# A change to a kernel

A Trainium2 kernel in raw Bass. Each change is traced through the code before it is run; then its result is given, and at the end why.

## The inputs

From the reference program:

~~~python
D_MODEL = 1024
BATCH = 1
SEQ = 1024
DEPTH = 1
HEAD_DIM = 64
N_Q_HEADS = D_MODEL // HEAD_DIM
N_KV_HEADS = N_Q_HEADS // 4
GQA_GROUP = N_Q_HEADS // N_KV_HEADS
ATTN_WIDTH = N_Q_HEADS * HEAD_DIM
KV_WIDTH = N_KV_HEADS * HEAD_DIM
WINDOW = 128
BLOCK = 128
CONV_WIDTH = D_MODEL
CONV_K = 3
D_FF = -(-8 * D_MODEL // (3 * 256)) * 256
SPLIT_SIZES = (ATTN_WIDTH, KV_WIDTH, KV_WIDTH, CONV_WIDTH, CONV_WIDTH, CONV_WIDTH, D_MODEL, D_MODEL)
IN_WIDTH = sum(SPLIT_SIZES)
SPLIT_POINTS = np.cumsum(SPLIT_SIZES)[:-1].tolist()
ALPHA = (2.0 * DEPTH) ** 0.25
BETA = (8.0 * DEPTH) ** -0.25
LN_EPS = 1e-5
NEG_INF = -1e30
kernel_name = "hybrid_shortconv_swa_sink_alibi_deepnorm"
_drawn_inputs = setup_inputs
def setup_inputs(seed: int = 0) -> dict:
    key = jax.random.key(seed)
    ks = jax.random.split(key, 13)
    f32 = jnp.float32
    x = jax.random.normal(ks[0], (BATCH, SEQ, D_MODEL), f32)
    w_in = jax.random.normal(ks[1], (DEPTH, D_MODEL, IN_WIDTH), f32) * D_MODEL ** -0.5
    conv_w = jax.random.normal(ks[2], (DEPTH, CONV_K, CONV_WIDTH), f32) * CONV_K ** -0.5
    attn_sinks = jax.random.normal(ks[3], (DEPTH, N_Q_HEADS), f32) * 0.5
    w_out = jax.random.normal(ks[4], (DEPTH, D_MODEL, D_MODEL), f32) * (D_MODEL ** -0.5 * BETA)
    ln1_g = 1.0 + 0.02 * jax.random.normal(ks[5], (DEPTH, D_MODEL), f32)
    ln1_b = 0.02 * jax.random.normal(ks[6], (DEPTH, D_MODEL), f32)
    w_gate = jax.random.normal(ks[7], (DEPTH, D_MODEL, D_FF), f32) * D_MODEL ** -0.5
    w_up = jax.random.normal(ks[8], (DEPTH, D_MODEL, D_FF), f32) * D_MODEL ** -0.5
    w_down = jax.random.normal(ks[9], (DEPTH, D_FF, D_MODEL), f32) * (D_FF ** -0.5 * BETA)
    ln2_g = 1.0 + 0.02 * jax.random.normal(ks[10], (DEPTH, D_MODEL), f32)
    ln2_b = 0.02 * jax.random.normal(ks[11], (DEPTH, D_MODEL), f32)
    return {"x": x, "w_in": w_in, "conv_w": conv_w, "attn_sinks": attn_sinks, "w_out": w_out,
            "ln1_g": ln1_g, "ln1_b": ln1_b, "w_gate": w_gate, "w_up": w_up, "w_down": w_down,
            "ln2_g": ln2_g, "ln2_b": ln2_b}
def setup_inputs(seed=0):
    import zlib
    import numpy as np
    out = dict(_drawn_inputs(seed))
    spreads = {}
    factors = {'attn_sinks': 7.906, 'ln2_g': 2.923, 'ln2_b': 2.83}
    for name, (base, spread) in spreads.items():
        noise = np.random.default_rng([zlib.crc32(name.encode()), seed]).standard_normal(out[name].shape)
        drawn = base * np.exp(spread * noise) if base else spread * noise
        out[name] = __import__('jax').numpy.asarray(drawn.astype(out[name].dtype))
    for name, factor in factors.items():
        out[name] = (out[name] * factor).astype(out[name].dtype)
    return out
~~~

## The kernel

This version passes the check below. Parts that the changes do not touch are left out, as marked.

~~~python
from contextlib import ExitStack
import numpy as np
import concourse.bass as bass
from concourse import mybir
F32 = mybir.dt.float32
F32R = mybir.dt.float32r
ALU = mybir.AluOpType
ACT = mybir.ActivationFunctionType
AX_X = mybir.AxisListType.X
P = 128
D = 1024
S = 1024
DT = D // P
HALF = 512
HD = 64
NQ, NKV = 16, 4
G = NQ // NKV
NB = S // P
DFF = 2816
FT = DFF // P
NG = FT // 2
ALPHA = 2.0 ** 0.25
EPS = 1e-5
NEG = -1e30
SCALE = HD ** -0.5
COL_Q, COL_K, COL_V = 0, D, D + NKV * HD
COL_CB = COL_V + NKV * HD
COL_CC, COL_CH, COL_GC, COL_GA = (COL_CB + D * n for n in (1, 2, 3, 4))
PRO_TILES = 4
TILES = [("q", 0), ("q", 1), ("ga", 0), ("ga", 1)] + [(x, j) for j in (0, 1) for x in ("cc", "ch", "gc", "cb")]
NT = len(TILES)
IN_TILES = PRO_TILES + NKV * NT
OUT_TILES = 2 * DT
COLS = {"q": COL_Q, "ga": COL_GA, "cc": COL_CC, "ch": COL_CH, "cb": COL_CB, "gc": COL_GC}
def head_schedule():
    first = 4
    steps = []
    for u in range(2 * NT):
        v = u - first
        if v >= 2 and v % 2 == 0 and (v - 2) // 2 < NB:
            steps.append(("scores", (v - 2) // 2))
        steps.append(("unit", u))
        if v >= 3 and v % 2 == 1 and (v - 3) // 2 < NB:
            steps.append(("turn", (v - 3) // 2))
        if v >= 4 and v % 2 == 0 and (v - 4) // 2 < NB:
            steps.append(("values", (v - 4) // 2))
    return steps
STEPS = head_schedule()
SOFT = 8
def turned(n, kb):
    return 0 if n == 0 else 2 * n - 1 + kb
NTURN = 2 * NB - 1
def build(nc, x, w_in, conv_w, sinks, w_out, ln1_g, ln1_b, w_gate, w_up, w_down, ln2_g, ln2_b, out):
    ctx = ExitStack()
    with ctx:
        def sem(name):
            return ctx.enter_context(nc.semaphore(name))
        def sb(stack, name, shape, dt=F32):
            return stack.enter_context(nc.sbuf_tensor(name, shape, dt))
        act_hi = sb(ctx, "act_hi", [P, DT, S], F32R)
        act_lo = sb(ctx, "act_lo", [P, DT, S], F32R)
        res = sb(ctx, "res", [P, DT, S])
        raw = sb(ctx, "raw", [P, 2, DT, P])
        w_hi = sb(ctx, "w_hi", [P, 2, DT, P], F32R)
        w_lo = sb(ctx, "w_lo", [P, 2, DT, P], F32R)
        ident = sb(ctx, "ident", [P, P])
        mean_of = sb(ctx, "mean_of", [P, P])
        cw = sb(ctx, "cw", [P, DT, 3])
        snk = sb(ctx, "snk", [P, NQ])
        lng = sb(ctx, "lng", [P, DT])
        lnb = sb(ctx, "lnb", [P, DT])
        std = sb(ctx, "std", [P, NB // 2])
        inv = sb(ctx, "inv", [P, NB // 2])
        eps = sb(ctx, "eps", [P, 1])
        with ExitStack() as st:
            q_st = sb(st, "q_st", [P, G, S], F32R)
            pt_hi = sb(st, "pt_hi", [P, 2, G * P], F32R)
            pt_lo = sb(st, "pt_lo", [P, 2, G * P], F32R)
            prob = sb(st, "prob", [P, G, 2 * P])
            ks_hi = sb(st, "ks_hi", [P, S], F32R)
            ks_lo = sb(st, "ks_lo", [P, S], F32R)
            vs = sb(st, "vs", [P, NB, 2 * HD], F32R)
            bias = sb(st, "bias", [P, G, 2 * P])
            negdist = sb(st, "negdist", [P, 2 * P])
            mask = sb(st, "mask", [P, 2 * P])
            ccs = sb(st, "ccs", [P, S])
            tga = sb(st, "tga", [P, 2, S])
# ... lines 88 to 108 left out
        ln2_rows = sb(late, "ln2_rows", [P, 2, D])
        sb(late, "spare", [P, HALF])
        raw_b = sb(late, "raw_b", [P, 2, DT, P])
# ... lines 112 to 114 left out
                m_hi.append(sb(st, f"m_hi{h}", [P, DT, HALF], F32R))
                m_lo.append(sb(st, f"m_lo{h}", [P, DT, HALF], F32R))
        with ExitStack() as st:
            w_hi_b = sb(st, "w_hi_b", [P, 2, DT, P], F32R)
            w_lo_b = sb(st, "w_lo_b", [P, 2, DT, P], F32R)
            wd_hi = sb(st, "wd_hi", [P, 2, D], F32R)
            wd_lo = sb(st, "wd_lo", [P, 2, D], F32R)
            raw_d = sb(st, "raw_d", [P, 2, D])
            hid_hi = sb(st, "hid_hi", [P, 2, S], F32R)
            hid_lo = sb(st, "hid_lo", [P, 2, S], F32R)
            tanh_g = sb(st, "tanh_g", [P, 2, HALF])
            hid = sb(st, "hid", [P, 2, HALF])
        with ExitStack() as st:
            ost = sb(st, "ost", [P, 4, D])
            bn = sb(st, "bn", [P, 2, 2, 6])
            mv = sb(st, "mv", [P, 2, 2])
            neg_mean = sb(st, "neg_mean", [P, 2])
            std2 = sb(st, "std2", [P, 2])
            inv2 = sb(st, "inv2", [P, 2])
        ps = ctx.enter_context(nc.psum_tensor("ps", [P, 8, HALF], F32))
        SCORE, TURN, OUT = 3, 5, 7
        scores_ps = ps[:, SCORE:SCORE + 2, :].rearrange("p b (g k) -> p (b g) k", k=2 * P)
        x_in = [sem(f"x_in{i}") for i in range(NB)]
        params_in = sem("params_in")
        w_in_s = [sem(f"w_landed{i}") for i in range(2)]
        tables = sem("tables")
        x_turned, x_hi_s, x_lo_s = sem("x_turned"), sem("x_hi_done"), sem("x_lo_done")
        w_hi_s, w_lo_s = sem("w_hi_done"), sem("w_lo_done")
        unit_s = sem("unit_done")
        k_copied, v_copied, v_turned, v_kept = sem("k_copied"), sem("v_copied"), sem("v_turned"), sem("v_kept")
        prep_act, prep_dve = sem("head_prep_act"), sem("head_prep_dve")
# ... lines 146 to 153 left out
        out_s, res_s = sem("out_unit_done"), sem("res_tile_done")
        acc_s, cen_s, sq_s = sem("channel_sum_step"), sem("centred"), sem("squared")
        even_s, odd_s, stat_s = sem("even_squares_step"), sem("odd_squares_step"), sem("stat_done")
        std_s, inv_s, norm_s = sem("std_done"), sem("inverse_done"), sem("normalised")
        n_hi_s, n_lo_s, scaled_s = sem("norm_hi_done"), sem("norm_lo_done"), sem("residual_scaled")
        fw_in = [sem(f"ffn_w_landed{i}") for i in range(6)]
        fw_hi_s, fw_lo_s = sem("ffn_w_hi_done"), sem("ffn_w_lo_done")
        f_s, d_s = sem("gate_up_unit_done"), sem("down_unit_done")
        silu_s, hid_s, add_s = sem("silu_act_step"), sem("hidden_step"), sem("down_added")
        rows_in = sem("ln2_rows_in")
        ot_s, bn_s, std2_s, inv2_s = sem("rows_turned"), sem("row_stats_step"), sem("row_std_done"), sem("row_inverse_done")
        rcen_s, rgam_s, rout_s = sem("rows_centred"), sem("rows_scaled"), sem("rows_done")
        stored = [sem(f"stored{i}") for i in range(4)]
        block = ctx.enter_context(nc.Block())
        def half(h):
            return slice(h * HALF, (h + 1) * HALF)
        def blk(n):
            return slice(n * P, (n + 1) * P)
        def fp(ap):
            return ap.bitcast(F32)
        def unit_bank(u):
            return u % 3
        def consumed(k, u):
            kind, j = TILES[u // 2]
            h = u % 2
            if kind == "q":
                return q_lo_s, 8 * k + 4 * j + 2 * h + 2
            if kind == "ga":
                return ga_s, 4 * k + 2 * j + h + 1
            if kind == "cc":
                return cc_s, 4 * k + 2 * j + h + 1
            if kind == "gc":
                return gc_s, 4 * k + 2 * j + h + 1
            return conv_s, 24 * k + 12 * j + (4 * h + 1 if kind == "ch" else 11 + h)
        def ffn_raw(s):
            return raw_b[:, s] if s < 2 else raw[:, s - 2] if s < 4 else raw_d[:, s - 4]
        def ffn_hi(s):
            return w_hi_b[:, s] if s < 2 else w_hi[:, s - 2] if s < 4 else wd_hi[:, s - 4]
        def ffn_lo(s):
            return w_lo_b[:, s] if s < 2 else w_lo[:, s - 2] if s < 4 else wd_lo[:, s - 4]
        def out_slot(v):
            return 4 + v % 2 if v in (10, 11, 14, 15) else 2 + v % 2
        def out_slot_free(v):
            return v - 1 if v < 10 else DT if v < 12 else v - 3
        def out_hi(v):
            hi = ffn_hi(out_slot(v))
            return hi if v not in (10, 11, 14, 15) else hi.rearrange("p (t c) -> p t c", c=P)
        def out_lo(v):
            lo = ffn_lo(out_slot(v))
            return lo if v not in (10, 11, 14, 15) else lo.rearrange("p (t c) -> p t c", c=P)
        OB = 4
        MEAN, VAR, INV = 6, 7, 5
        ROW_BANKS = [0, 2, 0, 2, 4, 6, 0, 2]
        def row_banks(i):
            return ps[:, ROW_BANKS[i]:ROW_BANKS[i] + 2, :]
        @block.sync
        def _(sp):
            def load_w(tile_slot, w, col):
                src = w[0, :, bass.ds(col, P)].rearrange("(t p) c -> p t c", p=P)
                sp.dma_start(raw[:, tile_slot], src).then_inc(w_in_s[tile_slot], 16)
            for i in range(4):
                sp.dma_start(xs[:, i, :], x[0, blk(i), :]).then_inc(x_in[i], 16)
            load_w(0, w_in, COL_K)
            for i in range(4, NB):
                sp.dma_start(xs[:, i, :], x[0, blk(i), :]).then_inc(x_in[i], 16)
            load_w(1, w_in, COL_K + P)
            with nc.allow_non_contiguous_dma(reason="per-channel parameters, loaded once"):
                sp.dma_start(snk[:], sinks[0:1, :].partition_broadcast(P)).then_inc(params_in, 16)
                for t in range(3):
                    sp.dma_start(cw[:, :, t], conv_w[0, t].rearrange("(m p) -> p m", p=P)).then_inc(params_in, 16)
                for dst, src in ((lng, ln1_g), (lnb, ln1_b)):
                    sp.dma_start(dst[:], src[0].rearrange("(m p) -> p m", p=P)).then_inc(params_in, 16)
            for t in (2, 3):
                sp.wait_ge(w_lo_s, t - 1)
                load_w(t % 2, w_in, COL_V + P * (t - 2))
            with sp.Fori(0, NKV) as k:
                for i, (kind, j) in enumerate(TILES):
                    sp.wait_ge(w_lo_s, k * NT + (PRO_TILES + i - 1))
                    load_w(i % 2, w_in, k * (2 * P) + (COLS[kind] + P * j))
            def load_ffn(g, s):
                if s < 4:
                    w = (w_gate, w_up)[s % 2]
                    src = w[0, :, bass.ds(g * (2 * P) + P * (s // 2), P)].rearrange("(t p) c -> p t c", p=P)
                else:
                    src = w_down[0, bass.ds(g * (2 * P) + P * (s - 4), P), :]
                sp.dma_start(ffn_raw(s), src).then_inc(fw_in[s], 16)
            for v in range(OUT_TILES):
                sp.wait_ge(w_lo_s, IN_TILES + v - 1)
                load_w(v % 2, w_out, P * (v % DT))
                if v == DT:
                    sp.wait_ge(merge_s, 2 * NKV)
                    load_ffn(0, 0)
                    load_ffn(0, 1)
            for s in (2, 3):
                sp.wait_ge(w_lo_s, IN_TILES + OUT_TILES - 3 + s)
                load_ffn(0, s)
            sp.wait_ge(out_s, OUT_TILES)
            load_ffn(0, 4)
            load_ffn(0, 5)
            with sp.Fori(1, NG) as g:
                for s in range(6):
                    sp.wait_ge(fw_lo_s, g * 6 + (s - 5))
                    load_ffn(g, s)
            sp.wait_ge(scaled_s, 2 * DT)
            for n, row in enumerate((ln2_g, ln2_b)):
                sp.dma_start(ln2_rows[:, n, :], row[0:1, :].partition_broadcast(P)).then_inc(rows_in, 16)
            for i in range(NB):
                sp.wait_ge(rout_s, i + 1)
                sp.dma_start(out[0, blk(i), :], ost[:, i % 4, :]).then_inc(stored[i % 4], 16)
            for i in range(4):
                sp.wait_ge(stored[i], 16 * NB // 4)
        @block.gpsimd
        def _(pool):
            pool.memset(ident[:], 0.0).then_inc(tables, 1)
            pool.wait_ge(tables, 1)
            pool.affine_select(out=ident[:], in_=ident[:], compare_op=ALU.not_equal, fill=1.0, base=0,
                               pattern=[[-1, P]], channel_multiplier=1).then_inc(tables, 1)
            pool.memset(mean_of[:], 1.0 / D).then_inc(tables, 1)
            pool.memset(eps[:], EPS).then_inc(tables, 1)
            pool.memset(u_pad[:, 0:2], 0.0).then_inc(tables, 1)
            pool.iota(negdist[:], pattern=[[1, 2 * P]], base=-P, channel_multiplier=-1,
                      allow_small_or_imprecise_dtypes=True).then_inc(tables, 1)
            pool.memset(mask[:], 0.0).then_inc(tables, 1)
            pool.wait_ge(tables, 7)
# ... lines 278 to 284 left out
            def low_part(count, slot):
                pool.wait_ge(w_hi_s, count)
                pool.tensor_tensor(w_lo[:, slot], raw[:, slot], fp(w_hi[:, slot]), ALU.subtract).then_inc(w_lo_s, 1)
            for t in range(6):
                low_part(t + 1, t % 2)
            def merge(k, h):
                pool.wait_ge(conv_s, k * 24 + (23 + h))
                pool.wait_ge(o_s, k * (3 * NB) + (3 * NB // 2) * (h + 1))
                both = res[:, bass.ds(k * 2, 2), half(h)]
                pool.tensor_tensor(both, both, tga[:, :, half(h)], ALU.add).then_inc(merge_s, 1)
            with pool.Fori(0, NKV) as k:
                for i in range(NT):
# ... lines 297 to 300 left out
            def ffn_low_part(g, s):
                pool.wait_ge(fw_hi_s, g * 6 + (s + 1))
                pool.tensor_tensor(ffn_lo(s), ffn_raw(s), fp(ffn_hi(s)), ALU.subtract).then_inc(fw_lo_s, 1)
            def channel_sum(q, m):
                if m == 0:
                    return
                pool.wait_ge(res_s, OB + DT * q + m + 1)
                first = res[:, 0, half(q)] if m == 1 else acc[:]
                if m == 1:
                    if q:
                        pool.wait_ge(stat_s, 1)
                else:
                    pool.wait_ge(acc_s, 7 * q + m - 1)
                pool.tensor_tensor(acc[:], first, res[:, m, half(q)], ALU.add).then_inc(acc_s, 1)
            def even_squares(q):
                for m in (2, 4, 6):
                    pool.wait_ge(sq_s, 8 * q + m + 1)
                    if m > 2:
                        pool.wait_ge(even_s, 3 * q + m // 2 - 1)
                    pool.tensor_tensor(sq_acc[:, 0], sq_acc[:, 0], sq[:, 0], ALU.add).then_inc(even_s, 1)
            def out_low_part(v):
                pool.wait_ge(w_hi_s, IN_TILES + v + 1)
                pool.tensor_tensor(out_lo(v), raw[:, v % 2], fp(out_hi(v)), ALU.subtract).then_inc(w_lo_s, 1)
# ... lines 324 to 340 left out
            ffn_low_part(0, 2)
            channel_sum(1, 6)
            ffn_low_part(0, 3)
            channel_sum(1, 7)
            even_squares(1)
            ffn_low_part(0, 4)
            ffn_low_part(0, 5)
            with pool.Fori(1, NG) as g:
                for s in range(6):
                    ffn_low_part(g, s)
            pool.wait_ge(rows_in, 32)
            for i in range(NB):
                pool.wait_ge(rgam_s, i + 1)
                pool.tensor_tensor(ost[:, i % 4, :], ost[:, i % 4, :], ln2_rows[:, 1, :], ALU.add).then_inc(rout_s, 1)
        @block.scalar
        def _(act):
            def high_part(landed, slot, free, count):
                act.wait_ge(w_in_s[slot], landed)
                if free is not None:
                    act.wait_ge(free, count)
                act.activation(w_hi[:, slot], raw[:, slot], ACT.Copy).then_inc(w_hi_s, 1)
            def x_high(i):
                act.wait_ge(x_turned, i + 1)
                st, cg = i // 2, i % 2
                act.activation(act_hi[:, 4 * cg:4 * cg + 4, blk(st)],
                               ps[:, 4 + i % 4, :].rearrange("p (c s) -> p c s", c=4), ACT.Copy).then_inc(x_hi_s, 1)
# ... lines 367 to 372 left out
            for n in range(2 * PRO_TILES):
# ... lines 374 to 376 left out
                if t < 2:
                    act.wait_ge(x_lo_s, 16)
                    for e in range(2):
                        for to in range(2):
                            act.activation(res[to * HD:(to + 1) * HD, 2 * (2 * t + e), half(h)],
                                           bank[e * HD:(e + 1) * HD, :], ACT.Copy).then_inc(k_copied, 1)
                else:
                    i = n - 4
                    if i >= 2:
                        act.wait_ge(v_turned, i - 1)
                    act.activation(yc[:, half(i % 2)], bank, ACT.Copy).then_inc(v_copied, 1)
                if h == 1:
                    high_part(16 * ((t + 2) // 2 + 1), t % 2, unit_s, n + 1)
            act.wait_ge(v_kept, 8)
            with act.Fori(0, NKV) as k:
                act.activation(ks_hi[:], res[:, bass.ds(k * 2, 1), :].rearrange("p a s -> p (a s)"), ACT.Copy).then_inc(prep_act, 1)
                act.activation(vs[:, :, 0:HD],
                               res[:, bass.ds(k * 2 + 1, 1), 0:NB * HD].rearrange("p a (b d) -> p (a b) d", b=NB),
# ... lines 395 to 443 left out
            def ffn_high_part(g, s, free, count):
                act.wait_ge(fw_in[s], (g + 1) * 16)
                act.wait_ge(free, count)
                act.activation(ffn_hi(s), ffn_raw(s), ACT.Copy).then_inc(fw_hi_s, 1)
            def squares(q, ms=range(DT)):
                for m in ms:
                    act.wait_ge(cen_s, 8 * q + m + 1)
                    if m >= 2 and 3 * q + (m - 2) // 2:
                        act.wait_ge((even_s, odd_s)[m % 2], 3 * q + (m - 2) // 2)
                    dst = sq_acc[:, m] if m < 2 else sq[:, m % 2]
                    act.activation(dst, res[:, m, half(q)], ACT.Square).then_inc(sq_s, 1)
            def root(q):
                act.wait_ge(stat_s, 3 * q + 2)
                act.activation(std[:], ps[:, VAR, 0:4], ACT.Sqrt, bias=eps[:]).then_inc(std_s, 1)
            def norm_high(q, ms):
                for m in ms:
                    act.wait_ge(norm_s, 8 * q + m + 1)
                    act.activation(act_hi[:, m, half(q)], res[:, m, half(q)], ACT.Identity,
                                   bias=lnb[:, m:m + 1]).then_inc(n_hi_s, 1)
            def out_high_part(v):
                act.wait_ge(w_in_s[v % 2], 16 * ((IN_TILES + v) // 2 + 1))
                act.wait_ge(out_s, out_slot_free(v))
                act.activation(out_hi(v), raw[:, v % 2], ACT.Copy).then_inc(w_hi_s, 1)
# ... lines 467 to 481 left out
            ffn_high_part(0, 3, out_s, 14)
            def silu(g, h, t):
                act.wait_ge(f_s, g * 8 + (4 * h + 2 * t + 1))
                if h:
                    act.wait_ge(hid_s, g * 12 + (3 * t + 1))
                act.activation(tanh_g[:, t], ps[:, 2 * t, :], ACT.Tanh, scale=0.5).then_inc(silu_s, 1)
                act.wait_ge(hid_s, g * 12 + (6 * h + 3 * t + 2))
                act.activation(hid_hi[:, t, half(h)], hid[:, t], ACT.Copy, scale=0.5).then_inc(silu_s, 1)
            squares(1)
            silu(0, 0, 0)
# ... lines 492 to 494 left out
            ffn_high_part(0, 4, out_s, OUT_TILES)
            ffn_high_part(0, 5, out_s, OUT_TILES)
            with act.Fori(0, NG - 1) as g:
                silu(g, 1, 0)
                silu(g, 1, 1)
                for s in range(4):
                    ffn_high_part(g + 1, s, f_s, g * 8 + 8)
                for s in (4, 5):
                    ffn_high_part(g + 1, s, d_s, g * 16 + 16)
                act.wait_ge(hid_s, g * 12 + 12)
                silu(g + 1, 0, 0)
                silu(g + 1, 0, 1)
            silu(NG - 1, 1, 0)
            silu(NG - 1, 1, 1)
            def row_centre(i):
                act.wait_ge(bn_s, 4 * i + 3)
                act.activation(std2[:, i % 2:i % 2 + 1], mv[:, i % 2, 1:2], ACT.Sqrt, bias=eps[:]).then_inc(std2_s, 1)
                act.wait_ge(bn_s, 4 * i + 4)
                if i >= 4:
                    act.wait_ge(stored[i % 4], 16 * (i // 4))
                act.activation(ost[:, i % 4, :].rearrange("p (b s) -> p b s", b=2), row_banks(i), ACT.Identity,
                               bias=neg_mean[:, i % 2:i % 2 + 1]).then_inc(rcen_s, 1)
            for i in range(NB):
                row_centre(i)
        @block.vector
        def _(dve):
            dve.wait_ge(tables, 13)
            for i in range(16):
                dve.wait_ge(x_hi_s, i + 1)
                st, cg = i // 2, i % 2
                dst = (slice(None), slice(4 * cg, 4 * cg + 4), blk(st))
                dve.tensor_tensor(act_lo[dst], ps[:, 4 + i % 4, :].rearrange("p (c s) -> p c s", c=4),
                                  fp(act_hi[dst]), ALU.subtract).then_inc(x_lo_s, 1)
            for i in range(4):
                j, h = i // 2, i % 2
                dve.wait_ge(v_turned, i + 1)
# ... lines 531 to 535 left out
            with dve.Fori(0, NKV) as k:
                def prep_done(n):
                    dve.wait_ge(prep_dve, k * 9 + n)
# ... lines 539 to 545 left out
                for g in range(G):
                    dve.scalar_tensor_tensor(out=bias[:, g], in0=negdist[:], scalar=slope[:, g:g + 1], in1=mask[:],
                                             op0=ALU.mult, op1=ALU.add).then_inc(prep_dve, 1)
                prep_done(6)
                dve.tensor_scalar(slope[:], slope[:], 2.0 ** (-8.0 * G / NQ), None, ALU.mult).then_inc(prep_dve, 1)
                dve.tensor_copy(snkc[:], snk[:, bass.ds(k * G, G)]).then_inc(prep_dve, 1)
                dve.tensor_copy(cwc[:], cw[:, bass.ds(k * 2, 2), :]).then_inc(prep_dve, 1)
                prep_done(9)
                def conv_done(j, n):
                    if 12 * j + n:
                        dve.wait_ge(conv_s, k * 24 + (12 * j + n))
                def unit(n):
                    kind, j = TILES[n // 2]
                    h = n % 2
# ... lines 560 to 592 left out
                def soft_done(n, step):
                    if SOFT * n + step:
                        dve.wait_ge(soft_s, k * (SOFT * NB) + (SOFT * n + step))
# ... lines 596 to 608 left out
                def normalise(n):
                    lo = P if n == 0 else 0
                    dve.wait_ge(exp_s, k * (5 * NB) + (5 * n + 5))
                    dve.tensor_tensor(rden[:], rsum[:], sink_e[:], ALU.add).then_inc(soft_s, 1)
                    soft_done(n, 6)
                    dve.reciprocal(rden[:], rden[:]).then_inc(soft_s, 1)
                    soft_done(n, 7)
                    dve.tensor_tensor(prob[:, :, lo:], prob[:, :, lo:],
                                      rden[:].rearrange("p (g o) -> p g o", o=1).broadcast_to([P, G, 2 * P - lo]),
                                      ALU.mult).then_inc(soft_s, 1)
                def gate_attention(n):
                    def o_done(i):
                        if 3 * n + i:
                            dve.wait_ge(o_s, k * (3 * NB) + (3 * n + i))
# ... lines 623 to 648 left out
            def mixer_low(h, m):
                dve.wait_ge(m_hi_s, DT * h + m + 1)
                dve.scalar_tensor_tensor(out=m_lo[h][:, m], in0=res[:, m, half(h)], scalar=0.5,
                                         in1=fp(m_hi[h][:, m]), op0=ALU.mult, op1=ALU.subtract).then_inc(m_lo_s, 1)
            def x_sum(h, m):
                dve.wait_ge(m_lo_s, DT * h + m + 1)
                dve.tensor_tensor(res[:, m, half(h)], fp(act_hi[:, m, half(h)]), fp(act_lo[:, m, half(h)]),
                                  ALU.add).then_inc(xsum_s, 1)
            def centre(q):
                def odd_squares(m):
                    dve.wait_ge(sq_s, 8 * q + m + 1)
                    if m > 3:
                        dve.wait_ge(odd_s, 3 * q + m // 2 - 1)
                    dve.tensor_tensor(sq_acc[:, 1], sq_acc[:, 1], sq[:, 1], ALU.add).then_inc(odd_s, 1)
# ... lines 663 to 670 left out
            def invert(q):
                dve.wait_ge(std_s, q + 1)
                dve.reciprocal(inv[:], std[:]).then_inc(inv_s, 1)
            def norm_low(q, m):
                dve.wait_ge(n_hi_s, 8 * q + m + 1)
                dve.scalar_tensor_tensor(out=act_lo[:, m, half(q)], in0=res[:, m, half(q)], scalar=lnb[:, m:m + 1],
                                         in1=fp(act_hi[:, m, half(q)]), op0=ALU.add,
                                         op1=ALU.subtract).then_inc(n_lo_s, 1)
            def normalise_half(q, ms):
                dve.wait_ge(stat_s, 3 * q + 3)
                dve.wait_ge(sq_s, 8 * q + 8)
                for m in ms:
                    tile = res[:, m, half(q)]
                    dve.scalar_tensor_tensor(out=tile, in0=tile, scalar=lng[:, m:m + 1], in1=ps[:, INV, :],
                                             op0=ALU.mult, op1=ALU.mult).then_inc(norm_s, 1)
                    if m > ms[0]:
                        norm_low(q, m - 1)
                norm_low(q, ms[-1])
            def scale_residual(q):
                dve.wait_ge(n_lo_s, 8 * q + 8)
                for m in range(DT):
                    dve.tensor_scalar(res[:, m, half(q)], res[:, m, half(q)], lnb[:, m:m + 1], ALPHA,
                                      ALU.add, ALU.mult).then_inc(scaled_s, 1)
# ... lines 694 to 696 left out
            for v in range(OUT_TILES):
# ... lines 698 to 702 left out
                dve.scalar_tensor_tensor(out=res[:, m, half(h)], in0=res[:, m, half(h)], scalar=ALPHA,
                                         in1=ps[:, v % OB, :], op0=ALU.mult, op1=ALU.add).then_inc(res_s, 1)
                if h == 0:
                    mixer_low(1, m)
# ... lines 707 to 714 left out
                if v == DT + 6:
                    scale_residual(0)
            def hidden(g, h, t):
                dve.wait_ge(silu_s, g * 8 + (4 * h + 2 * t + 1))
                if h:
                    dve.wait_ge(hid_s, g * 12 + (3 * t + 3))
                dve.scalar_tensor_tensor(out=hid[:, t], in0=tanh_g[:, t], scalar=1.0, in1=ps[:, 2 * t, :],
                                         op0=ALU.add, op1=ALU.mult).then_inc(hid_s, 1)
                dve.wait_ge(f_s, g * 8 + (4 * h + 2 * t + 2))
                dve.wait_ge(hid_s, g * 12 + (6 * h + 3 * t + 1))
                dve.tensor_tensor(hid[:, t], hid[:, t], ps[:, 2 * t + 1, :], ALU.mult).then_inc(hid_s, 1)
                dve.wait_ge(silu_s, g * 8 + (4 * h + 2 * t + 2))
                dve.scalar_tensor_tensor(out=hid_lo[:, t, half(h)], in0=hid[:, t], scalar=0.5,
                                         in1=fp(hid_hi[:, t, half(h)]), op0=ALU.mult,
                                         op1=ALU.subtract).then_inc(hid_s, 1)
            dve.wait_ge(res_s, OB + OUT_TILES)
            centre(1)
# ... lines 732 to 736 left out
            dve.wait_ge(scaled_s, 2 * DT)
            def add_down(g, v):
                h, m = v // DT, v % DT
                dve.wait_ge(d_s, g * 16 + (v + 1))
                dve.tensor_tensor(res[:, m, half(h)], res[:, m, half(h)], ps[:, 4 + v % 4, :],
                                  ALU.add).then_inc(add_s, 1)
            with dve.Fori(0, NG - 1) as g:
                hidden(g, 1, 0)
                hidden(g, 1, 1)
                for v in range(2 * DT):
                    add_down(g, v)
                dve.wait_ge(add_s, g * 16 + 16)
                dve.wait_ge(hid_s, g * 12 + 12)
                hidden(g + 1, 0, 0)
                hidden(g + 1, 0, 1)
            hidden(NG - 1, 1, 0)
            hidden(NG - 1, 1, 1)
            def row_stats(i):
                k = i % 2
                dve.wait_ge(ot_s, i + 1)
                for b in range(2):
                    dve.bn_stats(bn[:, k, b], row_banks(i)[:, b]).then_inc(bn_s, 1)
                dve.wait_ge(bn_s, 4 * i + 2)
                dve.bn_aggr(mv[:, k], bn[:, k].rearrange("p b s -> p (b s)")).then_inc(bn_s, 1)
                dve.wait_ge(bn_s, 4 * i + 3)
                dve.tensor_scalar(neg_mean[:, k:k + 1], mv[:, k, 0:1], -1.0, None, ALU.mult).then_inc(bn_s, 1)
            def row_scale(i):
                k = i % 2
                dve.wait_ge(std2_s, i + 1)
                dve.reciprocal(inv2[:, k:k + 1], std2[:, k:k + 1]).then_inc(inv2_s, 1)
                dve.wait_ge(rcen_s, i + 1)
                dve.wait_ge(inv2_s, i + 1)
                dve.scalar_tensor_tensor(out=ost[:, i % 4, :], in0=ost[:, i % 4, :], scalar=inv2[:, k:k + 1],
                                         in1=ln2_rows[:, 0, :], op0=ALU.mult, op1=ALU.mult).then_inc(rgam_s, 1)
            dve.wait_ge(rows_in, 32)
            for v in range(DT + 1):
                add_down(NG - 1, v)
            add_down(NG - 1, 9)
            row_stats(0)
            add_down(NG - 1, 10)
            add_down(NG - 1, 11)
            row_stats(1)
            row_scale(0)
            for v in range(12, 14):
                add_down(NG - 1, v)
            row_scale(1)
            for v in range(14, 16):
                add_down(NG - 1, v)
            for i in range(2, NB):
                row_stats(i)
                if i > 2:
                    row_scale(i - 1)
            row_scale(NB - 1)
        @block.tensor
        def _(pe):
            def product(bank, w_h, w_l, a_hi, a_lo, tiles, ready=None):
                for t in range(tiles):
                    if ready is not None:
                        ready(t)
                    pe.matmul(bank, w_h(t), a_hi(t), start=(t == 0), stop=False)
                    pe.matmul(bank, w_h(t), a_lo(t), start=False, stop=False)
                    last = pe.matmul(bank, w_l(t), a_hi(t), start=False, stop=(t == tiles - 1))
                return last
            def project(slot, h, bank, ready=None):
                return product(ps[:, bank, :], lambda t: w_hi[:, slot, t], lambda t: w_lo[:, slot, t],
                               lambda t: act_hi[:, t, half(h)], lambda t: act_lo[:, t, half(h)], DT, ready)
            pe.wait_ge(tables, 2)
            def turn_x(i):
                st, cg = i // 2, i % 2
                pe.wait_ge(x_in[st], 16)
                if i >= 4:
                    pe.wait_ge(x_lo_s, i - 3)
                for c in range(4):
                    last = pe.transpose(ps[:, 4 + i % 4, blk(c)], xs[:, st, blk(4 * cg + c)], ident[:])
                last.then_inc(x_turned, 1)
            def turn_v(i):
                pe.wait_ge(v_copied, i + 1)
                if i >= 2:
                    pe.wait_ge(v_kept, 2 * (i - 1))
                for b in range(4):
                    last = pe.transpose(ps[:, 3 + i % 2, blk(b)], yc[:, (i % 2) * HALF + b * P:(i % 2) * HALF + (b + 1) * P],
                                        ident[:])
                last.then_inc(v_turned, 1)
            for i in range(8):
                turn_x(i)
# ... lines 822 to 882 left out
            def mean(q):
                pe.wait_ge(acc_s, 7 * (q + 1))
                pe.matmul(ps[:, MEAN, :], mean_of[:], acc[:], start=True, stop=True).then_inc(stat_s, 1)
            def variance(q):
                pe.wait_ge(even_s, 3 * (q + 1))
                pe.wait_ge(odd_s, 3 * (q + 1))
                for b in range(4):
                    for part in range(2):
                        last = pe.matmul(ps[:, VAR, b:b + 1], sq_acc[:, part, blk(b)], mean_of[:, 0:1],
                                         start=(part == 0), stop=(part == 1))
                last.then_inc(stat_s, 1)
            def spread(q):
                pe.wait_ge(inv_s, q + 1)
                for b in range(4):
                    last = pe.matmul(ps[:, INV, blk(b)], inv[:, b:b + 1].broadcast_to([P, P]), ident[:],
                                     start=True, stop=True)
                last.then_inc(stat_s, 1)
            def weave(at, ready=None):
                def hook(t):
                    if ready is not None:
                        ready(t)
                    if t in at:
                        at[t]()
                return hook
            def project_out(h, v, w, bank, at={}):
                pe.wait_ge(w_lo_s, v + (IN_TILES + 1))
                pe.wait_ge(res_s, v + 1)
                return product(ps[:, bank, :], lambda t: out_hi(w)[:, t], lambda t: out_lo(w)[:, t],
                               lambda t: m_hi[h][:, t], lambda t: m_lo[h][:, t], DT,
                               weave(at, lambda t: pe.wait_ge(m_lo_s, DT * h + t + 1))).then_inc(out_s, 1)
            with pe.Fori(0, DT // OB) as i:
                for e in range(OB):
                    project_out(0, i * OB + e, e, e)
            for v in range(DT, 2 * DT):
                project_out(1, v, v, v % OB, {DT + 1: {0: lambda: mean(0)}, DT + 3: {4: lambda: variance(0)},
                                              DT + 4: {2: lambda: spread(0)}}.get(v, {}))
            def gate_up(g, h, s, ready=None):
                if h == 0:
                    pe.wait_ge(fw_lo_s, g * 6 + (s + 1))
                w_h, w_l = ffn_hi(s), ffn_lo(s)
                product(ps[:, s, :], lambda t: w_h[:, t], lambda t: w_l[:, t],
                        lambda t: act_hi[:, t, half(h)], lambda t: act_lo[:, t, half(h)], DT,
                        ready).then_inc(f_s, 1)
            def down(g, h, m):
                v = h * DT + m
                if m == 0:
                    pe.wait_ge(fw_lo_s, g * 6 + 6)
                    pe.wait_ge(hid_s, g * 12 + 6 * (h + 1))
                if v >= 4:
                    pe.wait_ge(add_s, g * 16 + (v - 3))
                product(ps[:, 4 + v % 4, :], lambda t: wd_hi[:, t, blk(m)], lambda t: wd_lo[:, t, blk(m)],
                        lambda t: hid_hi[:, t, half(h)], lambda t: hid_lo[:, t, half(h)], 2).then_inc(d_s, 1)
            head_hooks = {0: {4: lambda: mean(1)}, 2: {1: lambda: variance(1), 5: lambda: spread(1)}}
            for s in range(4):
                pe.wait_ge(res_s, OUT_TILES + s + 1)
                gate_up(0, 0, s, weave(head_hooks.get(s, {}),
                                       (lambda t: pe.wait_ge(n_lo_s, t + 1)) if s == 0 else None))
            def second_half(g):
                for s in range(4):
                    pe.wait_ge(hid_s, g * 12 + (3 * (s // 2) + 1 + s % 2))
                    gate_up(g, 1, s, (lambda t: pe.wait_ge(n_lo_s, DT + t + 1)) if s == 0 else None)
            with pe.Fori(0, NG - 1) as g:
                second_half(g)
                for h in range(2):
                    for m in range(DT):
                        down(g, h, m)
                for s in range(4):
                    pe.wait_ge(hid_s, g * 12 + (6 + 3 * (s // 2) + 1 + s % 2))
                    gate_up(g + 1, 0, s)
                pe.wait_ge(add_s, g * 16 + 2 * DT)
            second_half(NG - 1)
            for m in range(DT):
                down(NG - 1, 0, m)
            def turn_rows(i):
                pe.wait_ge(add_s, 16 * (NG - 1) + DT * (i // 4 + 1))
                if i >= 2:
                    pe.wait_ge(rcen_s, max(j for j in range(i) if ROW_BANKS[j] == ROW_BANKS[i]) + 1
                               if ROW_BANKS[i] in ROW_BANKS[:i] else 1)
                for c in range(DT):
                    last = pe.transpose(row_banks(i)[:, c // 4, blk(c % 4)], res[:, c, blk(i)], ident[:])
                last.then_inc(ot_s, 1)
            for m in range(DT):
                down(NG - 1, 1, m)
                if m in (1, 2):
                    turn_rows(m - 1)
            for i in range(2, NB):
                turn_rows(i)
_INS = ["x", "w_in", "conv_w", "attn_sinks", "w_out", "ln1_g", "ln1_b", "w_gate", "w_up", "w_down", "ln2_g", "ln2_b"]
def kernel(**inputs):
    import concourse.bacc as bacc
    from concourse.bass_utils import run_bass_kernel_spmd
    nc = bacc.Bacc("TRN2", target_bir_lowering=False, num_devices=1)
    arrays, args = {}, []
    for name in _INS:
        a = np.ascontiguousarray(inputs[name])
        arrays[f"in_{name}"] = a
        args.append(nc.dram_tensor(f"in_{name}", a.shape, mybir.dt.from_np(a.dtype), kind="ExternalInput").ap())
    out = nc.dram_tensor("out", (1, S, D), F32, kind="ExternalOutput").ap()
    build(nc, *args, out)
    r = run_bass_kernel_spmd(nc, [arrays], core_ids=[0])
    return r.results[0]["out"]
~~~

## The check

Each version is built for the chip and then run in the instruction-level simulator with its race detector on. The run must end, and the outputs must be finite and agree with the reference within bounds. A version can fail by a data race, a semaphore race, a deadlock, NaN or inf, wrong values, a read of memory that it has not written, or a refusal by the build. The simulator fills memory that was never written with NaN and refuses most reads of bytes that still belong to an earlier tile.

## Change 1, to the kernel above

~~~diff
--- before.py
+++ after.py
@@ -46,6 +46,8 @@
             steps.append(("values", (v - 4) // 2))
     return steps
 STEPS = head_schedule()
+LAST = [("unit", 0), ("rows", 0), ("unit", 1), ("silu", 0), ("rows", 1), ("unit", 2), ("rows", 2), ("unit", 3),
+        ("silu", 1)] + [("rows", i) for i in range(3, NB)]
 SOFT = 8
 def turned(n, kb):
     return 0 if n == 0 else 2 * n - 1 + kb
@@ -72,6 +74,11 @@
         std = sb(ctx, "std", [P, NB // 2])
         inv = sb(ctx, "inv", [P, NB // 2])
         eps = sb(ctx, "eps", [P, 1])
+        bn = sb(ctx, "bn", [P, 2, 2, 6])
+        mv = sb(ctx, "mv", [P, 2, 2])
+        neg_mean = sb(ctx, "neg_mean", [P, 2])
+        std2 = sb(ctx, "std2", [P, 2])
+        inv2 = sb(ctx, "inv2", [P, 2])
         with ExitStack() as st:
             q_st = sb(st, "q_st", [P, G, S], F32R)
             pt_hi = sb(st, "pt_hi", [P, 2, G * P], F32R)
@@ -124,13 +131,6 @@
             hid_lo = sb(st, "hid_lo", [P, 2, S], F32R)
             tanh_g = sb(st, "tanh_g", [P, 2, HALF])
             hid = sb(st, "hid", [P, 2, HALF])
-        with ExitStack() as st:
-            ost = sb(st, "ost", [P, 4, D])
-            bn = sb(st, "bn", [P, 2, 2, 6])
-            mv = sb(st, "mv", [P, 2, 2])
-            neg_mean = sb(st, "neg_mean", [P, 2])
-            std2 = sb(st, "std2", [P, 2])
-            inv2 = sb(st, "inv2", [P, 2])
         ps = ctx.enter_context(nc.psum_tensor("ps", [P, 8, HALF], F32))
         SCORE, TURN, OUT = 3, 5, 7
         scores_ps = ps[:, SCORE:SCORE + 2, :].rearrange("p b (g k) -> p (b g) k", k=2 * P)
@@ -163,6 +163,7 @@
         rows_in = sem("ln2_rows_in")
         ot_s, bn_s, std2_s, inv2_s = sem("rows_turned"), sem("row_stats_step"), sem("row_std_done"), sem("row_inverse_done")
         rcen_s, rgam_s, rout_s = sem("rows_centred"), sem("rows_scaled"), sem("rows_done")
+        last_s = sem("last_half_row_done")
         stored = [sem(f"stored{i}") for i in range(4)]
         block = ctx.enter_context(nc.Block())
         def half(h):
@@ -203,7 +204,9 @@
             return lo if v not in (10, 11, 14, 15) else lo.rearrange("p (t c) -> p t c", c=P)
         OB = 4
         MEAN, VAR, INV = 6, 7, 5
-        ROW_BANKS = [0, 2, 0, 2, 4, 6, 0, 2]
+        ROW_BANKS = [4, 6, 4, 6, 0, 2, 4, 6]
+        def row_out(i):
+            return raw_b[:, i % 4].rearrange("p t c -> p (t c)") if i % 4 < 2 else raw_d[:, i % 4 - 2]
         def row_banks(i):
             return ps[:, ROW_BANKS[i]:ROW_BANKS[i] + 2, :]
         @block.sync
@@ -257,11 +260,15 @@
             sp.wait_ge(scaled_s, 2 * DT)
             for n, row in enumerate((ln2_g, ln2_b)):
                 sp.dma_start(ln2_rows[:, n, :], row[0:1, :].partition_broadcast(P)).then_inc(rows_in, 16)
-            for i in range(NB):
+            for i in range(NB - 1):
                 sp.wait_ge(rout_s, i + 1)
-                sp.dma_start(out[0, blk(i), :], ost[:, i % 4, :]).then_inc(stored[i % 4], 16)
+                sp.dma_start(out[0, blk(i), :], row_out(i)).then_inc(stored[i % 4], 16)
+            i = NB - 1
+            for b, half_done in enumerate((rout_s, last_s)):
+                sp.wait_ge(half_done, NB if b == 0 else 1)
+                sp.dma_start(out[0, blk(i), half(b)], row_out(i)[:, half(b)]).then_inc(stored[i % 4], 16)
             for i in range(4):
-                sp.wait_ge(stored[i], 16 * NB // 4)
+                sp.wait_ge(stored[i], 16 * (NB // 4 + (i == 3)))
         @block.gpsimd
         def _(pool):
             pool.memset(ident[:], 0.0).then_inc(tables, 1)
@@ -350,8 +357,10 @@
                     ffn_low_part(g, s)
             pool.wait_ge(rows_in, 32)
             for i in range(NB):
+                cols = slice(0, HALF if i == NB - 1 else D)
                 pool.wait_ge(rgam_s, i + 1)
-                pool.tensor_tensor(ost[:, i % 4, :], ost[:, i % 4, :], ln2_rows[:, 1, :], ALU.add).then_inc(rout_s, 1)
+                pool.tensor_tensor(row_out(i)[:, cols], row_out(i)[:, cols], ln2_rows[:, 1, cols],
+                                   ALU.add).then_inc(rout_s, 1)
         @block.scalar
         def _(act):
             def high_part(landed, slot, free, count):
@@ -504,18 +513,22 @@
                 act.wait_ge(hid_s, g * 12 + 12)
                 silu(g + 1, 0, 0)
                 silu(g + 1, 0, 1)
-            silu(NG - 1, 1, 0)
-            silu(NG - 1, 1, 1)
             def row_centre(i):
                 act.wait_ge(bn_s, 4 * i + 3)
                 act.activation(std2[:, i % 2:i % 2 + 1], mv[:, i % 2, 1:2], ACT.Sqrt, bias=eps[:]).then_inc(std2_s, 1)
                 act.wait_ge(bn_s, 4 * i + 4)
                 if i >= 4:
                     act.wait_ge(stored[i % 4], 16 * (i // 4))
-                act.activation(ost[:, i % 4, :].rearrange("p (b s) -> p b s", b=2), row_banks(i), ACT.Identity,
-                               bias=neg_mean[:, i % 2:i % 2 + 1]).then_inc(rcen_s, 1)
-            for i in range(NB):
-                row_centre(i)
+                for bs in ((0, 2),) if i < NB - 1 else ((0, 1), (1, 2)):
+                    cols = slice(bs[0] * HALF, bs[1] * HALF)
+                    act.activation(row_out(i)[:, cols].rearrange("p (b s) -> p b s", s=HALF),
+                                   row_banks(i)[:, bs[0]:bs[1]], ACT.Identity,
+                                   bias=neg_mean[:, i % 2:i % 2 + 1]).then_inc(rcen_s, 1)
+            for step, n in LAST:
+                if step == "silu":
+                    silu(NG - 1, 1, n)
+                elif step == "rows":
+                    row_centre(n)
         @block.vector
         def _(dve):
             dve.wait_ge(tables, 13)
@@ -749,12 +762,10 @@
                 dve.wait_ge(hid_s, g * 12 + 12)
                 hidden(g + 1, 0, 0)
                 hidden(g + 1, 0, 1)
-            hidden(NG - 1, 1, 0)
-            hidden(NG - 1, 1, 1)
             def row_stats(i):
                 k = i % 2
-                dve.wait_ge(ot_s, i + 1)
                 for b in range(2):
+                    dve.wait_ge(ot_s, 2 * i + b + 1)
                     dve.bn_stats(bn[:, k, b], row_banks(i)[:, b]).then_inc(bn_s, 1)
                 dve.wait_ge(bn_s, 4 * i + 2)
                 dve.bn_aggr(mv[:, k], bn[:, k].rearrange("p b s -> p (b s)")).then_inc(bn_s, 1)
@@ -764,29 +775,23 @@
                 k = i % 2
                 dve.wait_ge(std2_s, i + 1)
                 dve.reciprocal(inv2[:, k:k + 1], std2[:, k:k + 1]).then_inc(inv2_s, 1)
-                dve.wait_ge(rcen_s, i + 1)
                 dve.wait_ge(inv2_s, i + 1)
-                dve.scalar_tensor_tensor(out=ost[:, i % 4, :], in0=ost[:, i % 4, :], scalar=inv2[:, k:k + 1],
-                                         in1=ln2_rows[:, 0, :], op0=ALU.mult, op1=ALU.mult).then_inc(rgam_s, 1)
+                for b in range(1 if i < NB - 1 else 2):
+                    cols = slice(0, D) if i < NB - 1 else half(b)
+                    dve.wait_ge(rcen_s, i + b + 1)
+                    dve.scalar_tensor_tensor(out=row_out(i)[:, cols], in0=row_out(i)[:, cols],
+                                             scalar=inv2[:, k:k + 1], in1=ln2_rows[:, 0, cols], op0=ALU.mult,
+                                             op1=ALU.mult).then_inc(rgam_s, 1)
             dve.wait_ge(rows_in, 32)
-            for v in range(DT + 1):
-                add_down(NG - 1, v)
-            add_down(NG - 1, 9)
-            row_stats(0)
-            add_down(NG - 1, 10)
-            add_down(NG - 1, 11)
-            row_stats(1)
-            row_scale(0)
-            for v in range(12, 14):
-                add_down(NG - 1, v)
-            row_scale(1)
-            for v in range(14, 16):
-                add_down(NG - 1, v)
-            for i in range(2, NB):
-                row_stats(i)
-                if i > 2:
-                    row_scale(i - 1)
-            row_scale(NB - 1)
+            for step, n in LAST:
+                if step == "silu":
+                    hidden(NG - 1, 1, n)
+                elif step == "rows":
+                    row_stats(n)
+                    row_scale(n)
+            last = row_out(NB - 1)[:, half(1)]
+            dve.wait_ge(rgam_s, NB + 1)
+            dve.tensor_tensor(last, last, ln2_rows[:, 1, half(1)], ALU.add).then_inc(last_s, 1)
         @block.tensor
         def _(pe):
             def product(bank, w_h, w_l, a_hi, a_lo, tiles, ready=None):
@@ -937,12 +942,12 @@
                 pe.wait_ge(res_s, OUT_TILES + s + 1)
                 gate_up(0, 0, s, weave(head_hooks.get(s, {}),
                                        (lambda t: pe.wait_ge(n_lo_s, t + 1)) if s == 0 else None))
-            def second_half(g):
+            def second_half(g, s):
+                pe.wait_ge(hid_s, g * 12 + (3 * (s // 2) + 1 + s % 2))
+                gate_up(g, 1, s, (lambda t: pe.wait_ge(n_lo_s, DT + t + 1)) if s == 0 else None)
+            with pe.Fori(0, NG - 1) as g:
                 for s in range(4):
-                    pe.wait_ge(hid_s, g * 12 + (3 * (s // 2) + 1 + s % 2))
-                    gate_up(g, 1, s, (lambda t: pe.wait_ge(n_lo_s, DT + t + 1)) if s == 0 else None)
-            with pe.Fori(0, NG - 1) as g:
-                second_half(g)
+                    second_half(g, s)
                 for h in range(2):
                     for m in range(DT):
                         down(g, h, m)
@@ -950,23 +955,28 @@
                     pe.wait_ge(hid_s, g * 12 + (6 + 3 * (s // 2) + 1 + s % 2))
                     gate_up(g + 1, 0, s)
                 pe.wait_ge(add_s, g * 16 + 2 * DT)
-            second_half(NG - 1)
-            for m in range(DT):
-                down(NG - 1, 0, m)
-            def turn_rows(i):
-                pe.wait_ge(add_s, 16 * (NG - 1) + DT * (i // 4 + 1))
-                if i >= 2:
-                    pe.wait_ge(rcen_s, max(j for j in range(i) if ROW_BANKS[j] == ROW_BANKS[i]) + 1
-                               if ROW_BANKS[i] in ROW_BANKS[:i] else 1)
-                for c in range(DT):
-                    last = pe.transpose(row_banks(i)[:, c // 4, blk(c % 4)], res[:, c, blk(i)], ident[:])
-                last.then_inc(ot_s, 1)
-            for m in range(DT):
-                down(NG - 1, 1, m)
-                if m in (1, 2):
-                    turn_rows(m - 1)
-            for i in range(2, NB):
-                turn_rows(i)
+            def last_rows(i):
+                g = NG - 1
+                pe.wait_ge(hid_s, g * 12 + 6 * (i // 4 + 1))
+                if i == 0:
+                    pe.wait_ge(fw_lo_s, g * 6 + 6)
+                if ROW_BANKS[i] in ROW_BANKS[:i]:
+                    pe.wait_ge(rcen_s, max(j for j in range(i) if ROW_BANKS[j] == ROW_BANKS[i]) + 1)
+                for b in range(2):
+                    bank = row_banks(i)[:, b]
+                    for c in range(4):
+                        pe.matmul(bank[:, blk(c)], res[:, 4 * b + c, blk(i)], ident[:], is_transpose=True,
+                                  start=(c == 0), stop=False)
+                    for t in range(2):
+                        pe.matmul(bank, hid_hi[:, t, blk(i)], wd_hi[:, t, half(b)], start=False, stop=False)
+                        pe.matmul(bank, hid_hi[:, t, blk(i)], wd_lo[:, t, half(b)], start=False, stop=False)
+                        last = pe.matmul(bank, hid_lo[:, t, blk(i)], wd_hi[:, t, half(b)], start=False, stop=(t == 1))
+                    last.then_inc(ot_s, 1)
+            for step, n in LAST:
+                if step == "unit":
+                    second_half(NG - 1, n)
+                elif step == "rows":
+                    last_rows(n)
 _INS = ["x", "w_in", "conv_w", "attn_sinks", "w_out", "ln1_g", "ln1_b", "w_gate", "w_up", "w_down", "ln2_g", "ln2_b"]
 def kernel(**inputs):
     import concourse.bacc as bacc
~~~

### Trace

1. The diff in order.
 - New `LAST` step list.
 - `bn, mv, neg_mean, std2, inv2` move to `ctx`, and `ost` is deleted.
 - New semaphore `last_s`.
 - `ROW_BANKS` becomes [4,6,4,6,0,2,4,6], and `row_out` maps rows onto `raw_b` and `raw_d`.
 - Sync: stores come from `row_out`, row 7 in two halves; the last wait on `stored[3]` changes.
 - Pool: the beta add covers half of row 7.
 - ACT: `row_centre` is split for row 7 and interleaved with silu.
 - DVE: `row_stats` waits per bank, `row_scale` is split for row 7, `add_down(NG - 1, ..)` is gone, and a last add is new.
 - PE: `down(NG-1)` and `turn_rows` become `last_rows`, with transposes and six matmuls per bank.

2. Space. Added to `ctx`: 96+16+8+8+8 = 136 bytes. Printed FFN-time set: 121 KiB of large `ctx` tensors (123904) + 260 small + 18432 for `ln2_rows`, `spare`, `raw_b` + 65536 = 208132; with 136 it is 208268. The Trainium skill's SBUF page gives about 208 KiB usable, 212992. Lines 88-108 and 112-114 are left out, so neither scope's total can be formed. Every later scope shifts by the same amount, so relative overlaps stay. Growth is small; a residual doubt remains.

3. Is the new product the same mathematics? `down` gave channels by tokens from `wd_hi[:, t, blk(m)]` and `hid_hi[:, t, half(h)]`. Now the stationary operand is `hid_hi[:, t, blk(i)]` (128 hidden by 128 tokens) and the moving operand is `wd_hi[:, t, half(b)]` (128 by 512). The result is tokens by channels 512b to 512b+511. Transposes of `res[:, 4*b+c, blk(i)]` land in `blk(c)` of that bank, channels 512b+128c. The layouts agree. hi·hi, hi·lo and lo·hi are all present for t=0,1.

4. Does the accumulation survive the transposes? c=0 has `start=True`: the bank's bits clear and columns 0-127 are written. c=1,2,3 have `start=False` onto clear bits, so they overwrite. The later matmuls have `start=False` and must add. The Trainium skill's PSUM page warns that 1- and 2-byte transposes never accumulate and that a bf16/fp8 one did not set bits, but says an fp32 transpose did set them. `res` and `ident` are F32 and `ps` is F32, so all 512 columns are set when the matmuls arrive. Nothing else starts a group in that bank before `last`. Operand order (data, then identity) equals that of `pe.transpose`, and the output dtype equals the input dtype.

5. Is `res` final when transposed? g=10 is never added into `res`. The loop's last trip, g=9, ends with `pe.wait_ge(add_s, g * 16 + 2 * DT)` = 160, which is all the `add_down` calls that remain. That also frees banks 4-7. No printed wait needs `add_s` or `d_s` above 160.

6. Are `hid` and `wd` ready? Rows 0-3 wait `hid_s` ≥ 126, the last low part of `hidden(10,0,1)`, which itself follows the ACT write of `hid_hi`. Rows 4-7 wait 132, after both half-1 units. Row 0 waits `fw_lo_s` ≥ 66, all six weight slots of g=10. Later rows follow it on PE.

7. Banks. Row 0: 4,5; row 1: 6,7. Row 2 in 4,5 waits `rcen_s` ≥ 1; row 3 waits 2. Row 4 in 0,1 and row 5 in 2,3 wait only `hid_s` 132: does a reader remain? Bank 0 is read by tanh and by the first `hidden` op, bank 1 by the second, banks 2,3 likewise; each precedes count 132. Row 6 waits `rcen_s` ≥ 3, row 7 waits 4. Each `rcen_s` follows stats through `bn_s`, so both DVE and ACT have left the banks. DVE stats on bank b=0 (`ot_s` ≥ 2i+1) overlap PE writing the other bank only; b=1 waits 2i+2. Closed.

8. Deadlock over `LAST`. PE unit 0 needs `hid_s` 121, unit 1 122, unit 2 124, unit 3 125: all met by the loop. Row 0 flows PE → DVE stats → ACT root and centre → DVE scale. Then silu 0 needs `f_s` 85 and 86, which PE gives in unit 1 after row 0. PE's row 2 needs `rcen_s` 1 from before silu 0. silu 1 needs 87 and 88, from units 2 and 3; PE reaches unit 3 with nothing pending on silu 1. Row 4's 132 comes from silu 1, which stands before row 3 on ACT and DVE. The earlier `dve.wait_ge(rows_in, 32)` depends on sync's loads, which need `fw_lo_s` up to 60 and `scaled_s`; those need only loop work already issued. No cycle.

9. Does writing `row_out` trample live data? Rows 0,1 use `raw_b`, last read by `ffn_low_part(10, 0)` and `(10, 1)`; rows 2,3 use `raw_d`, read by slots 4,5. `row_centre(0)` waits `bn_s`, which follows `ot_s`, which follows `fw_lo_s` ≥ 66. That covers Pool's reads, and ACT's own reads came before them. No `load_ffn` follows g=10. Rows 4-7 wait `stored[i % 4]` ≥ 16, the first store.

10. Statistics slots. Row 2 rewrites `mv[:, 0]`: ACT's root of row 0 was confirmed by `std2_s` 1. `neg_mean` rewrite: confirmed by `rcen_s` 1 in `row_scale(0)`. `std2` rewrite: ACT waits `bn_s` 11, issued after DVE saw `inv2_s` 1. `inv2` rewrite follows the earlier scale op on the same engine, with several waited operations between.

11. Row 7. ACT raises `rcen_s` to 8 and 9; DVE waits `i + b + 1` = 8, 9 and raises `rgam_s` to 8 and 9. Pool at i=7 waits 8 and adds columns 0-511, giving `rout_s` 8. DVE waits 9 and adds 512-1023, giving `last_s` 1. The column sets are disjoint and both only read `ln2_rows`. Sync stores each half after its own semaphore. `stored[3]` gets 16+16+16 = 48, and `16 * (NB // 4 + 1)` = 48. The only wait at 16 precedes row 7's stores, so neither can fill it.

12. Shapes. `row_out(7)[:, cols]` becomes [P,1,512] against `row_banks(7)[:, 0:1]`; other rows are [P,2,512]. Pool touches SBUF only. The small tiles have their writers before first reads. Each half store covers 128 partitions.

13. Weighing. No fault was found. The riskiest new access is accumulating onto transposed columns, closed by `start=(c == 0)` with fp32 transposes that set the bits; next is overwriting `raw_b`, closed by `pe.wait_ge(fw_lo_s, g * 6 + 6)`. Residual doubts are the builder's treatment of an open transpose group and the unseen space total. The forecast is a pass.

Verdict before the run: it passes the check (chance of passing: 85 in 100).

### Result

The version passed the check.

## Why change 1 passed

A near version failed with a data race:

~~~text
RaceCondition: Single-core race (core 0)
READ(wd_hi) without proper synchronization with prior op WRITE(bn) which is DVE instruction #1008, but this READ is only synchronized with DVE instructions through #1007.
Prior Instruction I-2302 : DVE BNStats wait:S[rows_turned]>=1 out=[dt.float32@bn_set:[[24, 128], [1, 6]]] in=[dt.float32@ps_set+2048:[[4096, 128], [1, 512]]]  update:S[row_stats_step]++1
Current Instruction I-4757 :  PE Matmult out=[dt.float32@ps_set+3072:[[4096, 128], [1, 512]]] in=[dt.float32r@wd_hi_set:[[2048, 128], [1, 512]], dt.float32r@hid_hi_set+128:[[2048, 128], [1, 128]]] start_tensor_calc=False stop_tensor_calc=False tile_size=(128, 128) tile_position=(0, 0) 
~~~

From that version to this one (the hunks that bear on the fault; 6 others are left out):

~~~diff
--- before.py
+++ after.py
@@ -75,4 +75,9 @@
         inv = sb(ctx, "inv", [P, NB // 2])
         eps = sb(ctx, "eps", [P, 1])
+        bn = sb(ctx, "bn", [P, 2, 2, 6])
+        mv = sb(ctx, "mv", [P, 2, 2])
+        neg_mean = sb(ctx, "neg_mean", [P, 2])
+        std2 = sb(ctx, "std2", [P, 2])
+        inv2 = sb(ctx, "inv2", [P, 2])
         with ExitStack() as st:
             q_st = sb(st, "q_st", [P, G, S], F32R)
@@ -127,11 +132,4 @@
             tanh_g = sb(st, "tanh_g", [P, 2, HALF])
             hid = sb(st, "hid", [P, 2, HALF])
-        with ExitStack() as st:
-            ost = sb(st, "ost", [P, 4, D])
-            bn = sb(st, "bn", [P, 2, 2, 6])
-            mv = sb(st, "mv", [P, 2, 2])
-            neg_mean = sb(st, "neg_mean", [P, 2])
-            std2 = sb(st, "std2", [P, 2])
-            inv2 = sb(st, "inv2", [P, 2])
         ps = ctx.enter_context(nc.psum_tensor("ps", [P, 8, HALF], F32))
         SCORE, TURN, OUT = 3, 5, 7
~~~

The easiest place to break was the storage of `bn`. In the near version `ost` and the statistics tiles sat in their own `ExitStack`, opened after the FFN one closed. Counted from a common scope start, `ost` takes 16384 bytes, exactly `w_hi_b` plus `w_lo_b` (8192 each). So `bn` starts where `wd_hi` starts, and the statistics tiles lie on the first columns of `wd_hi[:, 0]`.

The message fits: `BNStats` of row 0 writes `bn`. The matmul with `hid_hi_set+128` into `ps_set+3072` (bank 6, so row 1, b=0) reads `wd_hi` from its start, unordered with that write. The later rows still need those weights, so waiting for the write would only make the overwritten value certain. On a chip this would likely give wrong sums (not run).

In this version `bn = sb(ctx, "bn", [P, 2, 2, 6])` and its four companions live in `ctx`, apart from the FFN tiles.

The kernel before the change had the same overlap. There `add_down(NG - 1, 8)` waited on `d_s` for `down(NG - 1, 1, 0)`, the last reader of `blk(0)`, before `row_stats(0)`. `last_rows` removed that protection by reading `wd_hi` for every row. The deciding rule, that an overlaid tile may be written only after the last read of what lies under it, comes from the code and the message.

The trace in hindsight. The forecast was right, but the decisive overlap was never traced. Step 2 summed the 136 bytes and said "relative overlaps stay" without asking what the moved tiles had overlaid; in the deleted scope they lay on `wd_hi`, and that overlap ended. Step 9 covered the output rows only.

Step 8 has one false part: `f_s` "85 and 86, which PE gives in unit 1 after row 0". Unit 0 gives 85, before row 0; unit 1 gives 86. The order still holds.

Step 2 rested in part on left-out lines. The pass settles its space doubt, and step 13's about the builder and the transpose group in the simulator; the chip was not run.

To carry over. When a rewrite makes weights live through the row statistics, compute which tiles of the sibling scope the scratch tiles overlay, and check each against the new last read of those weights.
